# A change to a kernel

A Trainium2 kernel in raw Bass. Each change is traced through the code before it is run; then its result is given, and at the end why.

## The inputs

From the reference program:

~~~python
D_MODEL = 2048
BATCH = 1
SEQ = 256
DEPTH = 1
HEAD_DIM = 128
NSA_HEADS = 8
NSA_KV_HEADS = 2
CMP_LEN = 32
CMP_STRIDE = 16
CMP_HIDDEN = 2 * HEAD_DIM
SEL_BLOCK = 64
SEL_TOP_N = 16
NSA_WINDOW = 512
NSA_Q_CHUNK = 64
SWA_HEADS = 8
SWA_KV_HEADS = 2
SWA_WINDOW = 128
MOBA_HEADS = 8
MOBA_KV_HEADS = 2
MOBA_BLOCK = 256
MOBA_TOP_K = 3
MOBA_Q_CHUNK = 16
BAND_BLOCK = 128
N_BUCKETS = 32
BUCKET_MAX_DIST = 128
TOTAL_HEADS = NSA_HEADS + SWA_HEADS + MOBA_HEADS
N_BRANCHES = 3
MIX_WIDTH = NSA_HEADS * HEAD_DIM
D_FF = 4 * D_MODEL
RMS_EPS = 1e-6
NEG_INF = -1e30
FORCE_SCORE = 1e30
TINY = 1e-30
SPLIT_POINTS = tuple(int(v) for v in np.cumsum(SPLIT_SIZES)[:-1])
D_IN = sum(SPLIT_SIZES)
DEPTH_2 = 2
GRID_W = 64
CTX_LEN = 256
Q_BLOCK = 128
ROPE_BASE = 10000.0
EPS = 1e-6
NEG_INF_2 = -1e30
A_HEADS = 8
A_QK_DIM = 64
A_V_DIM = 128
B_HEADS = 8
B_KV_HEADS = 2
WINDOW = 128
NBAND = (WINDOW + Q_BLOCK - 1) // Q_BLOCK
PAD = NBAND * Q_BLOCK
BAND = (2 * NBAND + 1) * Q_BLOCK
D_V = 128
def setup_inputs(seed=0):
    out = dict(first_inputs(seed))
    for name, value in second_inputs(seed + 1).items():
        if name != "x":
            out[name + "_2"] = value
    return out
def setup_inputs(seed=0):
    import zlib
    import numpy as np
    out = dict(_drawn_inputs(seed))
    spreads = {}
    factors = {'cmp_pos': 5.284,
     'swa_sinks': 8.0,
     'norm_mix': 8.0,
     'norm_mlp': 3.857,
     'norm_final': 2.892,
     'b_mod_2': 8.0,
     'norm_g_2': 8.0,
     'final_g_2': 2.741,
     'a_lam_q1_2': 8.0,
     'a_lam_k1_2': 8.0,
     'a_lam_q2_2': 7.866,
     'a_lam_k2_2': 5.105,
     'a_sub_g_2': 8.0,
     'b_sink_2': 8.0,
     'c_q_g_2': 8.0,
     'c_k_g_2': 8.0,
     'd_q_a_g_2': 8.0,
     'd_kv_a_g_2': 8.0,
     'd_w_q_b_2': 4.755}
    for name, (base, spread) in spreads.items():
        noise = np.random.default_rng([zlib.crc32(name.encode()), seed]).standard_normal(out[name].shape)
        drawn = base * np.exp(spread * noise) if base else spread * noise
        out[name] = jnp.asarray(drawn.astype(out[name].dtype))
    for name, factor in factors.items():
        out[name] = (out[name] * factor).astype(out[name].dtype)
    return out
~~~

## The kernel

This version passes the check below. Parts that the changes do not touch are left out, as marked.

~~~python
from contextlib import ExitStack
import numpy as np
import concourse.bass as bass
from concourse import mybir
F32 = mybir.dt.float32
F32R = mybir.dt.float32r
ACT = mybir.ActivationFunctionType
ALU = mybir.AluOpType
AX = mybir.AxisListType
P = 128
DM = 2048
KT = DM // P
SEQ = 256
CTX = 256
HD = 128
G = 512
CH = 1024
# ... lines 18 to 20 left out
NM = 3 * DM // P
RAWS, SPLITS = 8, 4
# ... lines 23 to 26 left out
SCALE = HD ** -0.5
BUCKETS = 32
LAM_INIT = 0.2
class Step:
    def __init__(self, chunks, tiles, lhs, evac, width=G, wtiles=2):
# ... lines 32 to 38 stand in the diff
            out += [(self, c)] + self.mods.get(c, [])
        return out
class RowStep(Step):
    pass
class Stage:
    def __init__(self, steps):
        self.steps, self.hooks = steps, {}
    def hook(self, engine, step, c, f):
        self.hooks.setdefault((engine, step, c), []).append(f)
    def run_hooks(self, engine, step, c, eng):
        for f in self.hooks.get((engine, step, c), ()):
            f(eng)
# ... lines 51 to 53 left out
        self.raw = {}
# ... lines 55 to 58 left out
def count_stages(stages):
    total, raw = {"relu2": 1}, []
    for st in stages:
# ... lines 62 to 90 left out
        st.upto = dict(total)
# ... lines 92 to 96 left out
        self.sink, self.coeff, self.add, self.gate = sink, coeff, add, gate
def two_blocks(nc, A, C, out):
    ctx = ExitStack()
    with ctx:
        here = [nc.sbuf_base + (-nc.sbuf_base) % 64]
        fence = ctx.enter_context(nc.sbuf_tensor("fence", [P, (nc.sbuf_bytes_remaining - 256) // 4], F32))
        def place(name, shape, offset, dt=F32):
            return nc.alloc_sbuf_tensor_at(name, shape, dt, offset=offset)
# ... lines 105 to 111 left out
        def sem(name):
            return ctx.enter_context(nc.semaphore(name))
        def dram(name, shape):
            return nc.dram_tensor(name, shape, F32, kind="Internal").ap()
        raw = sb("raw", [P, RAWS, CH])
        w_hi = sb("w_hi", [P, SPLITS, CH], F32R)
        w_lo = sb("w_lo", [P, SPLITS, CH], F32R)
        act_hi_at, act_lo_at = take(32768), take(32768)
        a_hi = place("a_hi", [P, 8192], act_hi_at, F32R)
        a_lo = place("a_lo", [P, 8192], act_lo_at, F32R)
        XR = sb("XR", [P, 2, DM])
        CX_AT = take(16384)
        CX = place("CX", [P, 2, DM], CX_AT)
        MIX = CX
        stage_at = take(8192)
        stage = place("stage", [P, 4, G], stage_at)
        ident = sb("ident", [P, P])
# ... lines 129 to 142 left out
        AHI, ALO = (act_hi_at, act_hi_at + 32768), (act_lo_at, act_lo_at + 32768)
        acc = ctx.enter_context(nc.psum_tensor("acc", [P, 8, G], F32))
# ... lines 145 to 147 left out
        MODP = dram("MODP", (4, DM))
# ... lines 149 to 164 left out
            def f(part, kt, tt):
                o = off + kt * T + tt * P
                return (a_hi, a_lo)[part][:, o:o + P]
            return f
        def wcols(W, k0, n0, width=G, nk=2):
            return W.rearrange("(k p) n -> p k n", p=P)[:, k0:k0 + nk, n0:n0 + width]
        def group(W, n0, tiles, lhs, evac, kts=KT, k0=0, width=G):
# ... lines 172 to 188 left out
            def f(part, kt, tt):
                o = off + (tt - t0) // 2 * half + kt * 256 + (tt - t0) % 2 * P
                return (a_hi, a_lo)[part][:, o:o + P]
# ... lines 192 to 199 left out
        stages = {}
# ... lines 201 to 213 left out
            def f(kt):
                o = which * 1024 + kt * 30
                return cmp_v[:, o:o + 32]
# ... lines 217 to 219 left out
        cmp_rows_of = [RowStep([w1chunk(w, c) for c in range(8)], [(5 + 2 * w, 0)], lhs_cmp(w),
# ... lines 221 to 241 left out
        def in2_group(j):
# ... lines 243 to 245 left out
            row, scale = (j * G, 0.125 if j < 2 else 1.0) if j < 4 else ((j - 2) * G, SCALE)
# ... lines 247 to 249 left out
        def tokens(t, kt):
            return t[:, :].rearrange("p (s k t) -> p k s t", s=2, t=256)[:, kt]
# ... lines 252 to 272 left out
        out3_back.goes_on = True
# ... lines 274 to 288 left out
        NQ = len(vecs.pieces)
# ... lines 290 to 294 left out
        for q, (i, c) in enumerate(sorted(gate_spots)):
            stages["in3"].steps[i].mods.setdefault(c, []).append((gate_vec, KT + q))
        spots = [("qkv", i, c) for i in range(1, 10) for c in range(8)] + [("qkv_end", 0, c) for c in range(8)] + \
                [("gates_a", i, c) for i in range(2) for c in range(8)]
        late = [("branch", i, c) for i in range(3, 12) for c in range(4)] + \
               [("out1", i, c) for i in range(4) for c in range(8)] + [("mlp", i, c) for i in range(32) for c in range(8)]
# ... lines 301 to 310 stand in the diff
        for n, (i, c) in enumerate(cmp_spots):
            stages["gates_a"].steps[i].mods.setdefault(c, []).append((cmp_rows_of[n // 8], n % 8))
        raw_users = count_stages([stages[n] for n in order])
        setup_gp = sem("setup_gp")
        landed = [sem(f"landed{i}") for i in range(RAWS)]
        hi_ready, lo_ready = sem("hi_ready"), sem("lo_ready")
        w_used, row_used = sem("w_used"), sem("row_used")
        silu_th = sem("silu_th")
        acc_done = [sem(f"acc_done{b}") for b in range(4)]
        acc_free = [sem(f"acc_free{b}") for b in range(5)]
        stored = [sem(f"stored{b}") for b in range(5)]
        stage_bufs = [stage[:, b, :] for b in range(4)]
# ... lines 323 to 325 left out
        mc, ct, ones = sb("mc", [P, 2, 2, NM]), sb("ct", [P, KT, 2]), sb("ones", [P, 32])
# ... lines 327 to 329 left out
        SCR = (scr_at, nc.sbuf_usable_end - 64)
# ... lines 331 to 339 left out
        prod_g = place("prod_g", [P, 4, G], SCR[0] + 16384)
        prod3, gbc3 = place("prod3", [P, 2, G], CX_AT), place("gbc3", [P, DM], CX_AT + 4096)
        lanes = [place("lanes_a", [P, 2, CH], CX_AT), place("lanes_b", [P, 2, CH], SCR[0] + 16384 + (-SCR[0]) % 32),
                 place("lanes_c", [P, 2, CH], SCR[0] + 8192 + (-SCR[0]) % 32)]
        bias_row = [place("bias_row_a", [P, CH], CX_AT + 8192),
# ... lines 345 to 359 stand in the diff
            elif isinstance(s, RowStep):
                eng.wait_ge(row_used, s.row[len(s.chunks) - 1] + 1)
            else:
                eng.wait_ge(w_used, s.no[len(s.chunks) - 1] + 1)
        def sp_chunk(sp, g, c):
            n = g.raw[c]
            if n >= RAWS:
                user, m = raw_users[n - RAWS]
                if user == "split":
                    sp.wait_ge(lo_ready, m + 1)
                elif user == "row":
                    sp.wait_ge(row_used, m + 1)
                elif user == "gate":
                    sp.wait_ge(gate_done, m + 1)
                else:
                    sp.wait_ge(vec_ctx, m + 1)
                    sp.wait_ge(vec_x, m + 1)
            if isinstance(g, Matvec):
                sp.dma_start(raw[:, n % RAWS, :], g.chunk(c)).then_inc(landed[n % RAWS], 16)
            else:
                dst = raw[:, n % RAWS, 0:g.wtiles * g.width].rearrange("p (k n) -> p k n", k=g.wtiles)
                sp.dma_start(dst, g.chunks[c]).then_inc(landed[n % RAWS], 16)
# ... lines 382 to 398 left out
        def lanes_of(j):
            return lanes[0] if j == 1 else lanes[1 + j % 2]
# ... lines 401 to 407 left out
        def vec_begin(dve, j):
# ... lines 409 to 411 left out
            if j >= 2:
                dve.wait_ge(lanes_out, j - 1)
# ... lines 414 to 429 left out
        def gate_add(dve, q):
            n, k, lane_g = gate_vec.raw[q], q % KT, lanes_g[q // KT]
            dve.wait_ge(landed[n % RAWS], 16 * (n // RAWS + 1))
            x = raw[:, n % RAWS, :]
            if k == 0:
                nc.vector.tensor_scalar(lane_g[:, :], x, ct[:, 0, 1:2], None, ALU.mult).then_inc(gate_done, 1)
                return
# ... lines 437 to 462 stand in the diff
                pool.wait_ge(vec_x, KT * (j - 1) + 1)
            else:
                nc.gpsimd.memset(bias_of(j)[:, :], 0.0).then_inc(bias_zero, 1)
                pool.wait_ge(bias_zero, (0, 2, NQ - 1).index(j) + 1)
            layer, c = (0, j * CH) if j < 6 else (1, (j - 6) * CH)
            pool.dma_start(bias_of(j)[0:1, :], A["b_mod_2"][layer:layer + 1, c:c + CH]).then_inc(bias_in, 16)
# ... lines 469 to 491 stand in the diff
                dve.wait_ge(vec_ctx, KT * (j + 1))
# ... lines 493 to 500 stand in the diff
            dve.wait_ge(part_turned, n + 1)
# ... lines 502 to 508 stand in the diff
            for i in range(4):
                last = nc.scalar.activation(quad[where][:, i, :], part[where][32 * i:32 * i + 32, :], ACT.Copy,
# ... lines 511 to 517 stand in the diff
            nc.vector.tensor_reduce(total[where][:, :], quad[where][:, :, :].rearrange("p i n -> p n i"), AX.X, ALU.add)\
              .then_inc(lanes_added, 1)
            if j in (4, 5):
                dve.wait_ge(lanes_added, j + 1)
                if j == 5:
                    dve.wait_ge(rows_put, 32)
                nc.vector.transpose(gate_rows[:, :], total[where][:, :]).then_inc(rows_turned, 1)
# ... lines 525 to 531 stand in the diff
            if j in (4, 5):
                act.wait_ge(rows_turned, j - 3)
# ... lines 534 to 561 stand in the diff
            n, pairs = s.no[c], len(s.tiles) * s.wtiles
            upto = pairs if upto is None else upto
            if first == 0:
                pe.wait_ge(lo_ready, n + 1)
                if s.need:
                    s.need(pe, c)
            for i in range(first, upto):
                (bank, tt), k = s.tiles[i // s.wtiles], i % s.wtiles
                if c == 0 and k == 0 and s.fill[bank]:
                    pe.wait_ge(acc_free[bank], s.fill[bank])
                o = acc[:, bank, 0:s.width]
                kt = c * s.wtiles + k
                wh = w_hi[:, n % SPLITS, k * s.width:(k + 1) * s.width]
                wl = w_lo[:, n % SPLITS, k * s.width:(k + 1) * s.width]
                end = kt == len(s.chunks) * s.wtiles - 1 and s.evac["kind"] != "half"
                if s.turned:
                    o = acc[:, bank, :].rearrange("p (s t) -> p s t", s=2)
                    wh, wl = [x[:, tt * P:(tt + 1) * P] for x in (wh, wl)]
                    nc.tensor.matmul(o, wh, tokens(a_hi, kt), start=kt == 0, stop=False)
                    nc.tensor.matmul(o, wh, tokens(a_lo, kt), start=False, stop=False)
                    last = nc.tensor.matmul(o, wl, tokens(a_hi, kt), start=False, stop=end)
                    if end and bank in s.done:
                        last.then_inc(acc_done[bank], 1)
                    continue
                nc.tensor.matmul(o, s.lhs(0, kt, tt), wh, start=kt == 0 and not s.goes_on, stop=False)
                nc.tensor.matmul(o, s.lhs(0, kt, tt), wl, start=False, stop=False)
                last = nc.tensor.matmul(o, s.lhs(1, kt, tt), wh, start=False, stop=end)
                if end and bank in s.done:
# ... lines 590 to 600 stand in the diff
                pe.wait_ge(landed[r % RAWS], 16 * (r // RAWS + 1))
                if c == 0 and s is cmp_rows_of[0]:
                    pe.wait_ge(cmp_there, 1)
                elif c == 0 and s.fill.get(bank):
                    pe.wait_ge(acc_free[bank], s.fill[bank])
            for k in range(first, upto):
                kt, w = c * s.wtiles + k, s.width
                j = 32 * (kt % 4)
                last = nc.tensor.matmul(acc[j:j + 32, bank, 0:w], s.lhs(kt), raw[:, r % RAWS, k * w:(k + 1) * w],
                                        start=kt < 4, stop=kt >= len(s.chunks) * s.wtiles - 4)
            if upto == s.wtiles:
                last.then_inc(row_used, 1)
# ... lines 613 to 626 left out
        def pe_stream(pe, st):
            prev = None
            for i, s in enumerate(st.steps):
                for c in range(len(s.chunks)):
# ... lines 631 to 643 stand in the diff
                    if c == 3 and prev is not None and prev.evac["kind"] == "relu2":
                        pe_hidden(pe, prev)
                prev = s
# ... lines 647 to 658 left out
        def act_evac(act, s, tiles=None):
# ... lines 660 to 693 left out
        def dve_silu(dve, s, first=0, upto=4):
# ... lines 695 to 700 left out
        def dve_evac(dve, s, tiles=None):
# ... lines 702 to 706 left out
            for bank, tt in tiles or s.tiles:
# ... lines 708 to 711 left out
                    nc.vector.scalar_tensor_tensor(out=x, in0=acc[:, bank, :], scalar=e["scale"], in1=x,
                                                   op0=ALU.mult, op1=ALU.add).then_inc(acc_free[bank], 1)
                elif e["kind"] == "gresid":
# ... lines 715 to 717 left out
                    nc.vector.tensor_tensor(t, acc[:, bank, :], g, ALU.mult).then_inc(acc_free[bank], 1)
                    dve.wait_ge(acc_free[bank], s.fill[bank] + 1)
                    nc.vector.tensor_tensor(x, x, t, ALU.add).then_inc(gres_tmp, 1)
                else:
# ... lines 722 to 725 left out
                    nc.vector.scalar_tensor_tensor(out=dst, in0=gate_t[:, s.nth % 2, tt, :], scalar=1.0,
                                                   in1=acc[:, bank, :], op0=ALU.add, op1=ALU.mult)\
                      .then_inc(acc_free[bank], 1)
                    dve.wait_ge(acc_free[bank], s.fill[bank] + 1)
# ... lines 730 to 733 left out
            if e["kind"] == "branch":
                dve.wait_ge(branch_tmp, 2 * (s.nth + 1))
        LATE = ("qkv", "gates_a", "branch", "out1", "mlp", "out3")
# ... lines 737 to 742 stand in the diff
                if s is not None and i:
                    split(eng, s, 0)
                elif done is not None and done.front is not None:
                    if which == "dve":
# ... lines 747 to 754 left out
                if s is not None:
                    for g, c in s.order():
# ... lines 757 to 760 left out
                        if g is gate_vec:
                            if which == "dve":
                                gate_add(eng, c)
                            continue
                        if isinstance(g, RowStep):
                            continue
                        if c >= s.ahead:
# ... lines 768 to 774 stand in the diff
            stream(act, st, split_hi, act_evac, act_hidden, "act")
        def dve_stream(dve, st):
            stream(dve, st, split_lo, dve_evac, dve_hidden, "dve")
        def pool_store(pool, s):
            e = s.evac
            for bank, tt in s.tiles:
                pool.wait_ge(acc_free[bank], s.fill[bank] + 1)
# ... lines 782 to 836 left out
        class Prep:
# ... lines 838 to 847 left out
            def dst(self, t, tt, b):
                _, slot, k0 = tt
# ... lines 850 to 879 left out
        fd_tr, fd_hi, fd_lo, fd_cp = sem("fd_tr"), sem("fd_hi"), sem("fd_lo"), sem("fd_cp")
        feed_count, fd_copies = {"u": 0}, {"n": 0}
        class Feed:
# ... lines 883 to 898 left out
            def turned(self, eng, u):
                eng.wait_ge(fd_tr, self.u0 + u + 1)
            def ready(self, pe, u):
                pe.wait_ge(fd_lo, self.u0 + u + 1)
# ... lines 903 to 905 left out
            def halves(self, u):
                (pair, c), o = self.units[u], self.whole(u).start
                for k in range(2):
                    kt = 2 * c + k
                    yield (slice(o + 256 * k, o + 256 * k + 256), slice(256 * k, 256 * k + 256),
                           self.gain(pair)[:, kt:kt + 1], self.shift and self.shift(pair)[:, kt:kt + 1])
            def hi(self, act, u):
# ... lines 913 to 915 left out
                else:
                    for dst, src, g, t in self.halves(u):
                        if self.shift is None:
                            last = nc.scalar.activation(a_hi[:, dst], acc[:, self.bank(u), src], ACT.Copy, scale=g)
                        else:
                            nc.scalar.activation(acc[:, self.bank(u), src], acc[:, self.bank(u), src],
                                                 ACT.Identity, bias=t, scale=g).then_inc(fd_cp, 1)
# ... lines 923 to 926 left out
                last.then_inc(fd_hi, 1)
            def lo(self, dve, u):
                dve.wait_ge(fd_hi, self.u0 + u + 1)
# ... lines 930 to 932 left out
                else:
                    for dst, src, g, _ in self.halves(u):
                        last = nc.vector.scalar_tensor_tensor(out=a_lo[:, dst], in0=acc[:, self.bank(u), src], scalar=g,
# ... lines 936 to 942 stand in the diff
                            return self.ready(pe, 0)
                        if u == 1 and fed:
                            last(pe)
                            self.turn(pe, 2)
                        for x in ([0, 1] if u == 0 and not begun else [2] if u == 1 and late else []) + \
                                ([u + 2] if u + 2 < self.n and (u or not late) else []):
                            if x == u + 2 and (u or not late):
                                self.ready(pe, u)
# ... lines 951 to 957 stand in the diff
                    if u < fed or u in apart:
                        continue
                    stages[st].hook("act", i, c, lambda act, u=u: self.hi(act, u))
                    stages[st].hook("dve", i, c, lambda dve, u=u: self.lo(dve, u))
# ... lines 962 to 996 left out
        V_MIX, V_MLP, V_ZERO, V_NG, V_CTX, V_X = 0, 1, 2, 3, 4, 6
# ... lines 998 to 1018 left out
        o_done, e_done, at_saved, at_ss, at_rs = s("o_done"), s("e_done"), s("saved"), s("ss"), s("rs")
# ... lines 1020 to 1046 left out
        class Region:
            def __init__(self, passes, stage, shares, jb, tbanks, obanks, pb, pt, free, other=None):
# ... lines 1049 to 1055 left out
                where = []
# ... lines 1057 to 1065 left out
                ends, total = [], sum(w for _, w in where)
                for _, w in where:
                    ends.append((ends[-1] if ends else 0) + whole * w / total)
                at, used = 0, 0
# ... lines 1070 to 1086 left out
                first, last = {}, {}
# ... lines 1088 to 1105 left out
                begun = [0]
# ... lines 1107 to 1360 left out
            def join(self, dve, link, p, u):
                w, v = p.units[u], p.u0 + u
                st, first = at_st[:, v % 8, :], self.pb[:, v % self.npb, 0:w.keys]
# ... lines 1364 to 1369 left out
            def dve(self, dve):
                link = links["dve"]
                self.split(dve, split_lo, self.lo_at, -1)
                for p in self.passes:
# ... lines 1374 to 1389 left out
                    for j in range(1, p.J if p.exact is None else 0, 2):
                        dve.wait_ge(j_done, p.j0 + j + 1)
                        srcs, dst, scale = p.jobs[j]
# ... lines 1393 to 1484 left out
        def setup_act_loads(act):
            act.dma_start(gain_t[0:KT, :], A["norm_mix"][0].rearrange("(k p) -> k p", p=P)).then_inc(gains_in, 16)
            for dst, src in ((onehot_t[:, :], C["onehot"]), (relb_t[:, :], A["rel_bias"]), (bmask_t[:, :], C["bmask"])):
                act.dma_start(dst, src).then_inc(setup_in, 16)
        def setup_pool_loads(pool):
            rows = [A["c_ctx_2"], A["c_2"][0], A["norm_mlp"][0], A["norm_g_2"][0], A["norm_g_2"][1]]
# ... lines 1491 to 1497 left out
        def setup_gpsimd(pool):
# ... lines 1499 to 1502 left out
            nc.gpsimd.memset(ident[:, :], 0.0).then_inc(setup_gp, 1)
            pool.wait_ge(setup_gp, 1)
            nc.gpsimd.affine_select(out=ident[:, :], in_=ident[:, :], compare_op=ALU.not_equal, fill=1.0, base=0,
                                    pattern=[[-1, P]], channel_multiplier=1).then_inc(setup_gp, 1)
            pool.wait_ge(setup_gp, 2)
# ... lines 1508 to 1515 stand in the diff
            nc.scalar.activation(vec[:, V_MIX, :], acc[:, 7, 0:KT], ACT.Copy).then_inc(gain_ok, 1)
            act.wait_ge(gain_ok, 1)
        def setup_pe(pe):
            pe.wait_ge(gain_ok, 1)
            pe.wait_ge(setup_in, 16 * FIRST_LOADS)
            pe.wait_ge(setup_gp, 2)
            pe.wait_ge(setup_more, 16 * MORE_LOADS)
            nc.tensor.transpose(acc[:, 4, 0:6 * KT], gain_t[:, :], ident[0:6 * KT, 0:6 * KT]).then_inc(gain_tr, 1)
            nc.tensor.matmul(acc[0:24, 7, :], relb_t[:, :], onehot_t[:, :], start=True, stop=True)\
              .then_inc(brev_mm, 1)
        def setup_act(act):
            act.wait_ge(gain_tr, 2)
            nc.scalar.activation(cv[:, :, :].rearrange("p k v -> p v k"),
                                 acc[:, 4, KT:3 * KT].rearrange("p (v k) -> p v k", v=2), ACT.Copy).then_inc(cons_ok, 1)
            nc.scalar.activation(vec[:, V_MLP, :], acc[:, 4, 3 * KT:4 * KT], ACT.Copy).then_inc(cons_ok, 1)
            nc.scalar.activation(vec[:, V_NG:V_NG + 3:2, :], acc[:, 4, 4 * KT:6 * KT].rearrange("p (v k) -> p v k", v=2),
                                 ACT.Copy).then_inc(cons_ok, 1)
            act.wait_ge(cons_ok, 3)
            nc.scalar.activation(ct[:, :, :], cv[:, :, :], ACT.Tanh, scale=0.5).then_inc(silu_t, 1)
# ... lines 1535 to 1569 left out
        row = lambda i: vec[:, i, :]
        one = lambda n: [(0, c) for c in range(n)]
        x_rows = lambda pair, t, kt: XR[:, t, kt * P:(kt + 1) * P]
        f1 = Feed(one(8), [0], x_rows, lambda pair: row(V_MIX))
# ... lines 1574 to 1580 left out
        def added(pe, n):
            s_ = stages["out1"].steps[n]
            for bank, _ in s_.tiles:
                pe.wait_ge(acc_free[bank], s_.fill[bank] + 1)
# ... lines 1585 to 1591 stand in the diff
            pe.wait_ge(e_done, at1.passes[0].u0 + at1.passes[0].U)
            if u:
                pe.wait_ge(tc_done, at1.passes[-1].u0 + at1.passes[-1].U)
        f2.need = first_heads
# ... lines 1596 to 1603 left out
        def s4_act(act, tt):
            s_ = stages["out1"].steps[3]
            bank = s_.tiles[tt][0]
            act.wait_ge(acc_free[bank], s_.fill[bank] + 1)
# ... lines 1608 to 1615 left out
        def ctx_read(eng):
            wide = stages["in3"].steps[1]
# ... lines 1618 to 1634 left out
        def square(act, src, col, junk, scale=1.0):
# ... lines 1636 to 1747 left out
        f6.need = o2_need
# ... lines 1749 to 1807 left out
        stages["out2"].hook("dve", 0, 7, lambda dve: dve.wait_ge(gbc_in, 32))
# ... lines 1809 to 1824 left out
        f7 = Feed([(1, c) for c in range(8)] + [(0, c) for c in range(8)], [0, 4096],
                  lambda pair, t, kt: rows7[kt // 4 % 2][:, t, kt % 4 * P:(kt % 4 + 1) * P], mod_gain, mod_shift(1))
        def out2_rows(dve, r):
            pair, j = (1, 0)[r // 4], r % 4
# ... lines 1829 to 1835 stand in the diff
                x = (CX, XR)[pair][:, t, j * G:(j + 1) * G]
                nc.vector.tensor_scalar(rows7[r % 2][:, t, :], x, roots[:, 8 + 2 * pair + t:9 + 2 * pair + t], None,
                                        ALU.mult).then_inc(rw_ready, 1)
# ... lines 1839 to 1843 left out
            stages["in3_low"].hook("dve", 0, 2 + t, lambda dve, t=t: dve_evac(dve, stages["out2"].steps[3], stages["out2"].steps[3].tiles[2 + t:3 + t]))
# ... lines 1845 to 1901 left out
        def cmp_dve_blocks(dve, w):
            link = links["dve"]
            for kv in range(2):
# ... lines 1905 to 1907 left out
                pos = posT[:, w * 32:w * 32 + 1]
# ... lines 1909 to 1963 left out
        ga, gb = stages["gates_a"], stages["gates_b"]
        stages["qkv_end"].hook("pe", 0, 6, cmp_pe_prep)
        stages[spots[63][0]].hook("dve", *spots[63][1:], cmp_dve_zero)
        ga.hook("dve", 0, 0, cmp_dve_rows)
# ... lines 1968 to 1974 stand in the diff
        gb.hook("act", 0, 3, cmp_act_tanh)
        gb.hook("dve", 0, 3, cmp_dve_gelu)
        gb.hook("pe", 0, 4, cmp_pe_turn)
# ... lines 1978 to 2110 left out
        def passA(it):
# ... lines 2112 to 2114 left out
            parts = U2T[0:2048, 0:SEQ].rearrange("(s i h b p) t -> p s i h b t", s=2, i=4, h=2, b=4)[:, :, it]
# ... lines 2116 to 2183 left out
            def f(dve):
                dve.wait_ge(rows_in, 16 * p.rows_end)
                if p is passes2[4]:
                    dve.wait_ge(t_done, before.u0 + before.U)
                work(dve, links["dve"], p)
                dve.sem_inc(at_shaped, 1)
            before.parts[10 if p is passes2[4] else 9] = [f]
        for before, p in zip(passes2, passes2[1:]):
            shape_ahead(p, before)
            def need(sp, p=p, before=before):
                sp.wait_ge(at_shaped, p.no)
                sp.wait_ge(s_done, before.u0)
                if p in passes2[5:]:
                    sp.wait_ge(at_saved, 16 * passes2[3].saves_end)
# ... lines 2198 to 2202 left out
        B3 = passes2[7]
# ... lines 2204 to 2221 left out
        B3.parts[2] = [lambda dve: o2_gate(dve, 0)]
        B3.parts[6] = [lambda dve: o2_gate(dve, 1)]
        B3.turns = {8: [(f6, 0)], 9: [(f6, 1)], 10: [(f6, 2)]}
# ... lines 2225 to 2239 left out
        pb3, pt3 = ar("pb3", [P, 3, G]), ar("pt3", [P, 2, 4, P])
# ... lines 2241 to 2251 left out
        def turn_pairs(link, x, o, h, cs, part=(0, 6)):
# ... lines 2253 to 2304 left out
                def f(dve):
                    turn_pairs(link, qC[:, t:t + 1, :, :], 0, 64, (csC[:, 0, t:t + 1, :], csC[:, 1, t:t + 1, :]))
# ... lines 2307 to 2379 left out
        C0, C1, D0, D1, D2, D3 = passes3
# ... lines 2381 to 2388 left out
        f9.need = out3_need
        def front_need(pe, c):
            f9.ready(pe, max(c, 3))
        out3_front.need = front_need
# ... lines 2393 to 2399 left out
        C0.pool_parts[4] = [C1.roots]
        C1.pool_parts[4] = [lambda pool: last_gate(pool)]
        C1.parts[5] = D0.shape[0:1]
        C1.parts[6] = D0.shape[1:2]
        for p, after, at in ((D0, D1, 2), (D1, D2, 4), (D2, D3, 4)):
# ... lines 2405 to 2409 left out
        for p, first in ((D0, []), (D1, []), (D2, [(f9, 4)]), (D3, [(f9, 5)])):
            p.turned_first = first
        def spread(first, mid, end, U):
            return [first] * 3 + [mid] * (U - 3) + [end] * 2
        at3 = Region(passes3, stages["rest3"],
# ... lines 2415 to 2421 stand in the diff
        lq = place("lq", [P, 4, 768], xn_at + 16384)
        def p8_pool(pool):
            wait_stored(pool, "in3_low")
            pool.wait_ge(fd_lo, f7.u0 + f7.n)
# ... lines 2426 to 2476 left out
        for tt in range(2):
# ... lines 2478 to 2547 left out
        def _(sp):
            first = stages["qkv0"].steps[0]
# ... lines 2550 to 2718 left out
        pos = np.arange(SEQ)
# ... lines 2720 to 2749 left out
~~~

## The check

Each version is built for the chip and then run in the instruction-level simulator with its race detector on. The run must end, and the outputs must be finite and agree with the reference within bounds. A version can fail by a data race, a semaphore race, a deadlock, NaN or inf, wrong values, a read of memory that it has not written, or a refusal by the build. The simulator fills memory that was never written with NaN and refuses most reads of bytes that still belong to an earlier tile. The race detector takes semaphore waits and drains, with what follows from them, as order. Queue order serves between TensorE's matmuls and transposes, except in the row-tile case below; on another engine it does not order a compute instruction's write after an earlier compute instruction's read, whatever the distance. It also counts as data races, when nothing orders them, two engines on one PSUM bank and 32-partition quadrant, reads included; two matmuls from different row tiles of one tiling mode into one bank and quadrant; and two Pool instructions in which different Q7 cores both read or both write the same 16 partitions, the cores being counted from each operand's start partition. A wait on an engine's compute instruction covers its earlier compute instructions. Most reads of SBUF or PSUM bytes last written under another tensor's name are refused, padding included.

## Change 1, to the kernel above

~~~diff
--- before.py
+++ after.py
@@ -32,7 +32,7 @@
         self.chunks, self.tiles, self.lhs, self.evac = chunks, tiles, lhs, evac
         self.width, self.wtiles, self.mods = width, wtiles, {}
         self.ahead, self.goes_on, self.need, self.front = 1, False, None, None
-        self.raw, self.row, self.fill, self.turned = {}, {}, {}, False
+        self.raw, self.row, self.fill, self.turned, self.opens = {}, {}, {}, False, None
     def order(self):
         out = []
         for c in range(len(self.chunks)):
@@ -301,10 +301,7 @@
         ends = [("in2", 1, c) for c in (0, 1, 2, 3, 4, 5, 5, 6, 7, 7)] + [("in2", 2, c) for c in (0, 1, 1, 2, 3, 4)]
         vec_spots = [spots[40 * j + 1 + 5 * i // 2] for j in range(2) for i in range(KT)] + [late[1 + 4 * i] for i in range(KT)] + \
                     [late[76 + 36 * j + 9 * i // 4] for j in range(6) for i in range(KT)] + ends
-        sum_spots = [spots[49], spots[95], late[63]] + [late[76 + 36 * j + 37] for j in range(6)] + [("in2", 2, 5)]
-        keep_spots = [spots[55], ("gates_b", 0, 0), late[67]] + [late[76 + 36 * j + 43] for j in range(6)] + [("in2", 2, 7)]
-        sum_wide = [(spots, 42, 4), (spots, 83, 4), (late, 63, 2)] + [(late, 76 + 36 * j + 37, 4) for j in range(6)] + \
-                   [([("in2", 2, 5)], 0, 1)]
+        sum_wide = [(spots, 42), (spots, 83), (late, 63)] + [(late, 76 + 36 * j + 37) for j in range(6)]
         for q, (name, i, c) in enumerate(vec_spots):
             stages[name].steps[i].mods.setdefault(c, []).append((vecs, q))
         cmp_spots = [divmod(3 + c, 8) for c in range(10)] + [(1, 5 + c // 2) for c in range(6)]
@@ -345,15 +342,14 @@
                     place("bias_row_b", [P, CH], SCR[0] + 24576 + (-SCR[0]) % 32),
                     place("bias_row_c", [P, CH], SCR[0] + (-SCR[0]) % 32)]
         lanes_g = [place("lane_g0", [P, CH], SCR[0] + 29696), place("lane_g1", [P, CH], CX_AT + 11776)]
-        keep_g = [place("keep_g0", [P, G], SCR[0] + 33792), place("keep_g1", [P, G], CX_AT + 11776)]
+        PB3_AT = ALO[0] + 8192
         gate_done, gate_sum, gate_kept, gate_out = sem("gate_done"), sem("gate_sum"), sem("gate_kept"), sem("gate_out")
         rows_put = sem("rows_put")
         ct_ready, bias_in, bias_zero = sem("ct_ready"), sem("bias_in"), sem("bias_zero")
         vec_ctx, vec_x = sem("vec_ctx"), sem("vec_x")
-        lanes_done, lanes_out = sem("lanes_done"), sem("lanes_out")
+        lanes_out = sem("lanes_out")
         part_turned, part_added, quads_put, lanes_added, rows_turned = (
             sem("part_turned"), sem("part_added"), sem("quads_put"), sem("lanes_added"), sem("rows_turned"))
-        WIDE = tuple(range(NQ - 1))
         def wait_done(eng, s, bank):
             if bank in s.done:
                 eng.wait_ge(acc_done[bank], s.done[bank] + 1)
@@ -437,26 +433,42 @@
             dve.wait_ge(gate_done, q)
             nc.vector.scalar_tensor_tensor(out=lane_g[:, :], in0=x, scalar=ct[:, k, 1:2], in1=lane_g[:, :],
                                            op0=ALU.mult, op1=ALU.add).then_inc(gate_done, 1)
-        def gate_lanes(pe, j):
-            pe.wait_ge(gate_done, KT * (j + 1))
-            if j == 0:
-                pe.wait_ge(e_done, B3.u0 + B3.U)
-            else:
-                pe.wait_ge(gate_kept, 1)
-            for h in range(2):
-                last = nc.tensor.matmul(acc[32 * h:32 * h + 32, 7, :], ones[:, 0:32], lanes_g[j][:, h * G:(h + 1) * G],
-                                        start=True, stop=True)
-            last.then_inc(gate_sum, 1)
-        def gate_keep(act, j):
-            act.wait_ge(gate_sum, j + 1)
-            nc.scalar.activation(keep_g[j][0:64, :], acc[0:64, 7, :], ACT.Copy).then_inc(gate_kept, 1)
+        gate_turn = [[stage[:, b, :] for b in range(2)], [place(f"gate_turn{b}", [P, G], PB3_AT + 2048 * b) for b in range(2)]]
+        gate_at = [stage_at + 4096, PB3_AT + 4096]
+        gate_part = [place(f"gate_part{i}", [P, 32], o) for i, o in enumerate(gate_at)]
+        gate_quad = [place(f"gate_quad{i}", [32, 4, 32], o + 128) for i, o in enumerate(gate_at)]
+        gate_total = [place(f"gate_total{i}", [32, 32], o + 640) for i, o in enumerate(gate_at)]
+        gate_row = [place(f"gate_row{i}", [32, 32], o + 768) for i, o in enumerate(gate_at)]
+        gate_turned, gate_quads, gate_added = sem("gate_turned"), sem("gate_quads"), sem("gate_added")
+        def gate_half(dve, j, h):
+            if h == 0:
+                dve.wait_ge(gate_done, KT * (j + 1))
+            t = gate_turn[j][h]
+            nc.vector.transpose(t[:, :], lanes_g[j][:, h * G:(h + 1) * G]).then_inc(gate_turned, 1)
+            dve.wait_ge(gate_turned, 2 * j + h + 1)
+            nc.vector.tensor_reduce(gate_part[j][:, 16 * h:16 * h + 16], t[:, :].rearrange("p (b r) -> p b r", r=32), AX.X,
+                                    ALU.add).then_inc(gate_sum, 1)
+        def gate_move(act, j):
+            act.wait_ge(gate_sum, 2 * (j + 1))
+            for i in range(4):
+                last = nc.scalar.activation(gate_quad[j][:, i, :], gate_part[j][32 * i:32 * i + 32, :], ACT.Copy)
+            last.then_inc(gate_quads, 1)
+        def gate_total_row(dve, j):
+            dve.wait_ge(gate_quads, j + 1)
+            nc.vector.tensor_reduce(gate_total[j][:, :], gate_quad[j][:, :, :].rearrange("p i n -> p n i"), AX.X, ALU.add)\
+              .then_inc(gate_added, 1)
+            dve.wait_ge(gate_added, j + 1)
+            nc.vector.transpose(gate_row[j][:, :], gate_total[j][:, :]).then_inc(gate_kept, 1)
+        def gate_put(act, j):
             act.wait_ge(gate_kept, j + 1)
-            act.dma_start(MODP[0:1, j * CH:(j + 1) * CH].rearrange("a (h n) -> (a h) n", h=2), keep_g[j][0:64:32, :])\
-                .then_inc(gate_out, 16)
-        stages["out2"].hook("pe", 3, 1, lambda pe: gate_lanes(pe, 0))
-        stages["out2"].hook("act", 3, 3, lambda act: gate_keep(act, 0))
-        stages["in3_g0"].hook("pe", 0, 3, lambda pe: gate_lanes(pe, 1))
-        stages["in3_g0"].hook("act", 0, 7, lambda act: gate_keep(act, 1))
+            act.dma_start(MODP[0, j * CH:(j + 1) * CH].rearrange("(b n) -> b n", b=32), gate_row[j][:, :]).then_inc(gate_out, 16)
+        for j, (name, places) in enumerate((("out2", [(3, 1), (3, 2), (3, 3), (3, 4), (3, 5)]),
+                                            ("in3_g0", [(0, 1), (0, 2), (0, 3), (0, 5), (0, 7)]))):
+            for (i, c), engine, f in zip(places, ("dve", "dve", "act", "dve", "act"),
+                                         (lambda e, j=j: gate_half(e, j, 0), lambda e, j=j: gate_half(e, j, 1),
+                                          lambda e, j=j: gate_move(e, j), lambda e, j=j: gate_total_row(e, j),
+                                          lambda e, j=j: gate_put(e, j))):
+                stages[name].hook(engine, i, c, f)
         def vec_bias(pool, j):
             if j not in (0, 2, NQ - 1):
                 pool.wait_ge(vec_ctx, KT * (j - 1) + 1)
@@ -469,23 +481,13 @@
         def vec_beside(pool, q):
             if q % KT == 8 and q // KT not in (1, NQ - 2, NQ - 1):
                 vec_bias(pool, q // KT + 1)
-        def lanes_add(pe, j, first=0, upto=2 * CH // P):
-            if first == 0:
-                pe.wait_ge(vec_ctx, KT * (j + 1))
-                pe.wait_ge(vec_x, KT * (j + 1))
-                if j:
-                    pe.wait_ge(lanes_out, j)
-            for i in range(first, upto):
-                v, n = divmod(i, CH // P)
-                last = nc.tensor.matmul(acc[:, 4, i:i + 1], lanes_of(j)[:, v, n * P:(n + 1) * P],
-                                        ones[:, 0:1], start=True, stop=True)
-            if upto == 2 * CH // P:
-                last.then_inc(lanes_done, 1)
-        fold_at = [CX_AT + 12288 + 2048, stage_at + 4096]
+        def scratch_of(j):
+            return 0 if j < 2 else 1 if j < NQ - 1 else 2
+        fold_at = [CX_AT + 12288 + 2048, stage_at + 4096, SCR[0] + 20480]
         part = [place(f"fold_part{i}", [P, 64], o) for i, o in enumerate(fold_at)]
         quad = [place(f"fold_quad{i}", [32, 4, 64], o + 256) for i, o in enumerate(fold_at)]
         total = [place(f"fold_total{i}", [32, 64], o + 1280) for i, o in enumerate(fold_at)]
-        turn_a = place("fold_turn", [P, G], CX_AT + 12288)
+        turn_a, turn_c = place("fold_turn", [P, G], CX_AT + 12288), place("fold_turn_c", [P, 2, G], SCR[0] + 16384)
         gate_rows = place("fold_rows", [32, 64], fold_at[1] + 1536)
         def lanes_part(dve, j, q):
             if q == 0:
@@ -493,8 +495,8 @@
                 dve.wait_ge(vec_x, KT * (j + 1))
                 if j:
                     dve.wait_ge(quads_put, j)
-            n, where = 4 * j + q, int(j >= 2)
-            t = stage_bufs[q % 2] if where else turn_a[:, :]
+            n, where = 4 * j + q, scratch_of(j)
+            t = (turn_a[:, :], stage_bufs[q % 2], turn_c[:, q % 2, :])[where]
             if n:
                 dve.wait_ge(part_added, n)
             nc.vector.transpose(t, lanes_of(j)[:, q // 2, q % 2 * G:(q % 2 + 1) * G]).then_inc(part_turned, 1)
@@ -502,7 +504,7 @@
             nc.vector.tensor_reduce(part[where][:, 16 * q:16 * q + 16], t.rearrange("p (b r) -> p b r", r=32), AX.X,
                                     ALU.add).then_inc(part_added, 1)
         def lanes_quads(act, j):
-            where = int(j >= 2)
+            where = scratch_of(j)
             act.wait_ge(part_added, 4 * (j + 1))
             if j:
                 act.wait_ge(lanes_added, j)
@@ -511,7 +513,7 @@
                                             scale=0.5 if j in (4, 5) else 1.0)
             last.then_inc(quads_put, 1)
         def lanes_total(dve, j):
-            where = int(j >= 2)
+            where = scratch_of(j)
             dve.wait_ge(quads_put, j + 1)
             if j:
                 dve.wait_ge(lanes_out, j)
@@ -525,7 +527,7 @@
         def lanes_put(act, j):
             act.wait_ge(lanes_added, j + 1)
             layer, c = (0, 8 * j) if j < 6 else (1, 8 * (j - 6))
-            cols = total[int(j >= 2)][:, :].rearrange("p (v n q) -> p v n q", v=2, q=4)
+            cols = total[scratch_of(j)][:, :].rearrange("p (v n q) -> p v n q", v=2, q=4)
             for q in range(4):
                 last = nc.scalar.activation(mc[32 * q:32 * q + 32, layer, :, c:c + 8], cols[:, :, :, q], ACT.Copy)
             last.then_inc(lanes_out, 1)
@@ -534,28 +536,18 @@
                 for v in range(2):
                     act.dma_start(MODF[0, v, (j - 4) * CH:(j - 3) * CH].rearrange("(b n) -> b n", b=32),
                                   gate_rows[:, 32 * v:32 * v + 32]).then_inc(rows_put, 16)
-        def lanes_keep(act, j):
-            act.wait_ge(lanes_done, 1)
-            layer, c = (0, 8 * j) if j < 6 else (1, 8 * (j - 6))
-            nc.scalar.activation(mc[:, layer, :, c:c + 8], acc[:, 4, 0:16].rearrange("p (v n) -> p v n", v=2), ACT.Copy,
-                                 scale=0.5 if j in (4, 5) else 1.0)\
-              .then_inc(lanes_out, 1)
-        beside = {}
-        for j, ((name, i, c), (name2, i2, c2)) in enumerate(zip(sum_spots, keep_spots)):
-            if j in WIDE:
-                places, at, _ = sum_wide[j]
+        for j in range(NQ):
+            if j == NQ - 1:
+                parts = [("in2", 2, 5), ("in2", 2, 5), ("in2", 2, 6), ("in2", 2, 6)]
+                ends_ = [("in2", 2, 7)] * 3
+            else:
+                places, at = sum_wide[j]
                 step = 1 if j in (1, 2) else 2
-                for q in range(4):
-                    name, i, c = places[at + step * q]
-                    stages[name].hook("dve", i, c, lambda dve, j=j, q=q: lanes_part(dve, j, q))
-                for n, engine, f in ((8, "act", lanes_quads), (9, "dve", lanes_total), (11, "act", lanes_put)):
-                    name, i, c = places[at + n]
-                    stages[name].hook(engine, i, c, lambda eng, f=f, j=j: f(eng, j))
-                continue
-            places, at, wide = sum_wide[j]
-            for m in range(wide):
-                beside[places[at + m]] = (j, 16 // wide * m, 16 // wide * (m + 1))
-            stages[name2].hook("act", i2, c2, lambda act, j=j: lanes_keep(act, j))
+                parts, ends_ = [places[at + step * q] for q in range(4)], [places[at + n] for n in (8, 9, 11)]
+            for q, (name, i, c) in enumerate(parts):
+                stages[name].hook("dve", i, c, lambda dve, j=j, q=q: lanes_part(dve, j, q))
+            for (name, i, c), engine, f in zip(ends_, ("act", "dve", "act"), (lanes_quads, lanes_total, lanes_put)):
+                stages[name].hook(engine, i, c, lambda eng, f=f, j=j: f(eng, j))
         def pe_chunk(pe, s, c, first=0, upto=None):
             if isinstance(s, RowStep):
                 return pe_rows(pe, s, c, first, upto)
@@ -590,11 +582,35 @@
                     last.then_inc(acc_done[bank], 1)
             if upto == pairs:
                 last.then_inc(w_used, 1)
-        def pe_chunk_and_lanes(pe, s, c, j, first, upto):
-            pairs = len(s.tiles) * s.wtiles
-            for i in range(pairs):
-                pe_chunk(pe, s, c, i, i + 1)
-                lanes_add(pe, j, first + (upto - first) * i // pairs, first + (upto - first) * (i + 1) // pairs)
+        def product(s, kt, bank, tt, w, part, start=False):
+            if s.turned:
+                return nc.tensor.matmul(acc[:, bank, :].rearrange("p (s t) -> p s t", s=2), w[:, tt * P:(tt + 1) * P],
+                                        tokens((a_hi, a_lo)[part], kt), start=start, stop=False)
+            return nc.tensor.matmul(acc[:, bank, 0:s.width], s.lhs(part, kt, tt), w, start=start, stop=False)
+        def pe_chunk_high_first(pe, s, c):
+            n = s.no[c]
+            pairs = [(bank, tt, k) for bank, tt in s.tiles for k in range(s.wtiles)]
+            pe.wait_ge(hi_ready, n + 1)
+            if s.need:
+                s.need(pe, c)
+            for bank, tt, k in pairs:
+                if c == 0 and k == 0 and s.fill[bank]:
+                    pe.wait_ge(acc_free[bank], s.fill[bank])
+                kt = c * s.wtiles + k
+                product(s, kt, bank, tt, w_hi[:, n % SPLITS, k * s.width:(k + 1) * s.width], 0,
+                        start=kt == 0 and not s.goes_on)
+                if not s.opens or c:
+                    product(s, kt, bank, tt, w_hi[:, n % SPLITS, k * s.width:(k + 1) * s.width], 1)
+            if s.opens and c == 0:
+                s.opens(pe)
+                for bank, tt, k in pairs:
+                    product(s, k, bank, tt, w_hi[:, n % SPLITS, k * s.width:(k + 1) * s.width], 1)
+            pe.wait_ge(lo_ready, n + 1)
+            for bank, tt, k in pairs:
+                last = product(s, c * s.wtiles + k, bank, tt, w_lo[:, n % SPLITS, k * s.width:(k + 1) * s.width], 0)
+            last.then_inc(w_used, 1)
+        def high_first(s, c):
+            return c < len(s.chunks) - 1 and s.ahead == 1 and (c or len(s.tiles) == 2)
         def pe_rows(pe, s, c, first=0, upto=None):
             upto, r, (bank, _) = s.wtiles if upto is None else upto, s.raw[c], s.tiles[0]
             if first == 0:
@@ -631,13 +647,13 @@
                     if st.name == "mlp" and s.evac["kind"] == "resid" and s.evac["n"] == 0 and c in (0, 6):
                         pe.wait_ge(hl_done, prev.nth + (0 if c == 0 else 1))
                     st.run_hooks("pe_pre", i, c, pe)
-                    if (st.name, i, c) in beside:
-                        pe_chunk_and_lanes(pe, s, c, *beside[(st.name, i, c)])
-                    elif s.front is not None and c >= s.front:
+                    if s.front is not None and c >= s.front:
                         first = len(s.tiles) // 2 * s.wtiles
                         for c1 in range(c, len(s.chunks)) if c == s.front else ():
                             pe_chunk(pe, s, c1, 0, first)
                         pe_chunk(pe, s, c, first)
+                    elif high_first(s, c):
+                        pe_chunk_high_first(pe, s, c)
                     else:
                         pe_chunk(pe, s, c, 4 if c < s.ahead > 1 else 0)
                     st.run_hooks("pe", i, c, pe)
@@ -737,6 +753,7 @@
         def stream(eng, st, split, evac, hidden, which):
             steps = st.steps
             if not st.split:
+                st.run_hooks(which, 0, 0, eng)
                 split(eng, steps[0], 0)
             for i, s in enumerate(steps + [None]):
                 done = steps[i - 1] if i else None
@@ -768,7 +785,8 @@
                             split(eng, s, c)
                         if later and c == 2:
                             evac(eng, done)
-                        st.run_hooks(which, i, c, eng)
+                        if st.split or i or c:
+                            st.run_hooks(which, i, c, eng)
                         if c == 6 and i and steps[i - 1].evac["kind"] == "relu2":
                             hidden(eng, steps[i - 1])
         def act_stream(act, st):
@@ -936,7 +954,7 @@
                                                               in1=a_hi[:, dst].bitcast(F32), op0=ALU.mult,
                                                               op1=ALU.subtract)
                 last.then_inc(fd_lo, 1)
-            def beside(self, pos, need=None, early={}, begun=False, fed=0, last=None, apart=(), late=False):
+            def beside(self, pos, need=None, early={}, begun=False, fed=0, last=None, apart=(), late=False, opens=False):
                 for u in range(self.n):
                     def pre(pe, u=u):
                         if u == 0 and fed:
@@ -951,7 +969,13 @@
                             if need:
                                 need(pe, x)
                             self.turn(pe, x)
-                        self.ready(pe, u)
+                            if opens and u == 0:
+                                for _ in range(8):
+                                    nc.tensor.transpose(acc[:, 4, 0:P], ident[:, :], ident[:, :])
+                        if u or not opens:
+                            self.ready(pe, u)
+                        else:
+                            pe.wait_ge(fd_hi, self.u0 + 1)
                     st, i, c = pos[u]
                     stages[st].hook("pe_pre", i, c, pre)
                     st, i, c = early.get(u, pos[u])
@@ -1508,8 +1532,10 @@
             setup_pool_loads(pool)
             vec_bias(pool, 0)
         def first_gain_pe(pe):
+            pe.wait_ge(setup_gp, 2)
+            for _ in range(10):
+                nc.tensor.transpose(acc[:, 4, 0:P], ident[:, :], ident[:, :])
             pe.wait_ge(gains_in, 16)
-            pe.wait_ge(setup_gp, 2)
             nc.tensor.transpose(acc[:, 7, 0:KT], gain_t[0:KT, :], ident[0:KT, 0:KT]).then_inc(gain_tr, 1)
         def first_gain_act(act):
             act.wait_ge(gain_tr, 1)
@@ -1585,7 +1611,8 @@
         gains_in, x_in = sem("gains_in"), [sem(f"x_in{i}") for i in range(5)]
         def x_there(pe, u):
             pe.wait_ge(x_in[u if u < 2 else u // 2 + 1], 16)
-        f1.beside([("qkv0", 0, c) for c in range(8)], x_there, late=True)
+        f1.beside([("qkv0", 0, c) for c in range(8)], x_there, late=True, opens=True)
+        stages["qkv0"].steps[0].opens = lambda pe: f1.ready(pe, 0)
         def heads_done(pe):
             pe.wait_ge(e_done, at1.passes[-1].u0 + at1.passes[-1].U)
         def first_heads(pe, u):
@@ -1829,7 +1856,7 @@
             if j == 0:
                 dve.wait_ge(rt_pow, 4 + r // 4)
             if r == 1:
-                dve.wait_ge(gate_sum, 1)
+                dve.wait_ge(gate_sum, 2)
             if r >= 2:
                 f7.turned(dve, 2 * (r - 2) + 1)
             for t in range(2):
@@ -1968,7 +1995,9 @@
         ga.hook("dve", 0, 1, lambda dve: cmp_dve_blocks(dve, 0))
         ga.hook("dve", 0, 2, lambda dve: cmp_dve_blocks(dve, 1))
         for n, (i, c) in enumerate(cmp_spots):
-            ga.hook("pe", i, c, lambda pe, n=n: pe_rows(pe, cmp_rows_of[n // 8], n % 8))
+            if n % 2:
+                ga.hook("pe", i, c, lambda pe, n=n: pe_rows(pe, cmp_rows_of[n // 8], n % 8 - 1))
+                ga.hook("pe", i, c, lambda pe, n=n: pe_rows(pe, cmp_rows_of[n // 8], n % 8))
         gb.hook("act", 0, 1, cmp_act_copy)
         gb.hook("pe", 0, 1, cmp_pe_add)
         gb.hook("dve", 0, 2, cmp_dve_inner)
@@ -2415,7 +2444,8 @@
                      [(3, 5, 6, spread(5.2, 5.2, 5.2, 8)), (1, 3, 4, spread(2.8, 2.8, 2.8, 8)),
                       (1, 3, 4, spread(3.3, 3.3, 3.3, 4)), (1, 2.5, 2.5, spread(2.2, 2.2, 2.2, 4)),
                       (1, 1.5, 2.5, spread(1.4, 1.4, 1.4, 4)), (1, 1.5, 2, spread(0.9, 0.9, 0.9, 4))],
-                     (6, 7), (6,), (7,), pb3, pt3, lambda pe: pe.wait_ge(gate_kept, 2))
+                     (6, 7), (6,), (7,), pb3, pt3, lambda pe: None)
+        C0.act_parts["rows", 0] = [lambda act: act.wait_ge(gate_out, 32)]
         p8_in, p8_ss, p8_rs = (sem(n) for n in ("p8_in", "p8_ss", "p8_rs"))
         lr = place("lr", [P, 4, 768], xn_at)
         gq, gk = place("gq", [P, 512], xn_at + 12288), place("gk", [P, 256], xn_at + 14336)
~~~

### Trace

1. The hunks in order.
   - `Step` gains `opens`.
   - `sum_spots` and `keep_spots` go. `sum_wide` keeps nine entries.
   - `keep_g` and `lanes_done` go. `PB3_AT = ALO[0] + 8192` is added.
   - The gate sums leave PE bank 7 for DVE transposes and reduces, with scratch in `stage` (j=0) and at `PB3_AT` (j=1). Semaphores: `gate_turned`, `gate_sum`, `gate_quads`, `gate_added`, `gate_kept`, `gate_out`.
   - The last vector piece leaves PE bank 4 for a third scratch, `turn_c` and `fold_at[2]`, in SCR.
   - `pe_chunk_high_first` replaces `pe_chunk` for most chunks.
   - `stream` runs the (0,0) hooks of a stage without `split` before its first split.
   - `Feed.beside` gains `opens`, with dummy transposes into bank 4. `first_gain_pe` gains ten more.
   - `out2_rows` waits `gate_sum` 2. Compressed rows are issued in pairs. The at3 `free` wait becomes nothing, and `C0.act_parts` waits `gate_out` 32.

2. Gate arithmetic. The transpose works on 32x32 blocks, so `t[32i+a, 32b+r]` is `lane[32i+r, 32b+a]`. The reduce over r gives `part[32i+a, b]`, for b = 0..15 at h=0 and 16..31 at h=1. `gate_quad[a,i,b]` gathers the four partition groups and `gate_total[a,b]` sums them. The last transpose gives `gate_row[b,a]`, which is column 32b+a. The DMA view `(b n) -> b n` with b=32 puts it at j*1024+32b+a. The values are right.

3. Gate counts. j=0: `gate_done` 16, `gate_turned` 1 then 2, `gate_sum` 2, `gate_quads` 1, `gate_added` 1, `gate_kept` 1, `gate_out` 16. j=1 ends at 32, 4, 4, 2, 2, 2, 32. Each read follows a wait on its producer. Within a j the DVE reduce of half 0 and transpose of half 1 touch different `t` buffers. All columns of `gate_part` are written before ACT reads them. Each counter has one incrementing engine, except the DMA's. Counts close.

4. Does `out2_rows`' `gate_sum` wait block DVE on itself? The second increment comes from DVE at out2 (3,2). `out2_rows` at j=0 waits `rt_pow`, a row norm that needs all column groups of out2, the last of which is step 3. The r=1 call therefore belongs after step 3, and the wait finds a count already issued.

5. Scratch sizes. `gate_part` is 128 bytes, `gate_quad` 512 from +128, `gate_total` 128 from +640, `gate_row` 128 from +768, ending at 896. In `stage` this lies in buffer 2 (4096 to 6144), and `gate_turn` fills buffers 0 and 1. At PB3 the turns take 0 to 4096 and the rest ends at 4992, inside the 6144 bytes of `[P, 3, G]`. No overlap within the set.

6. Who next writes buffer 2 while the `gate_row0` DMA may still be reading? The Trainium skill says DMA completion is known only from the full semaphore increment, so a later ACT or DVE store into `stage` needs `gate_out` 16 behind it. No added line gives that wait to `in3_low`'s evacuation. The evacuation's own lines are left out, so its buffer and waits cannot be settled. `gate_rows` already sends DMAs from this same buffer before in2's stores, and the wait covering those is also in unshown lines. This stays an open risk of a data race.

7. The PB3 scratch lies in `a_lo`, bytes 8192 to 13184. Does in3_g0 or in3 read there while DVE transposes at (0,1)? `gate_half(1)` waits only `gate_done` 32, DVE's own count. DVE's evacuations wait `acc_done` or `w_used` of the steps that DVE itself evacuates, which orders those steps' finished PE reads; the steps of in3 are not among them. Which half in3_g0 reads is in left-out lines. Later `pb3` writes are covered on ACT by `act.wait_ge(gate_out, 32)`, which follows every gate step. Open, smaller than step 6.

8. Last vector piece, j=9 if NQ is 10 (160 spots over KT=16). `lanes_of(9)` is `lanes_c`, SCR+8192 to 16384 plus alignment. `turn_c` is SCR+16384 to 20480, and the fold scratch 20480 to 22016, inside old `lanes_b`. `lanes_b` last served j=8, whose reads end before `quads_put` 9, which `lanes_part(9, 0)` waits. If SCR[0] were not a multiple of 32, the printed offsets would put the end of `lanes_c` up to 28 bytes into `turn_c`. SCR's base is left out, but `here` starts at a multiple of 64 and the takes shown are multiples of 64, so zero slip is likely.

9. j=9 hooks: parts at in2 (2,5),(2,5),(2,6),(2,6), ends at (2,7). ACT runs quads then put, and DVE runs total between: quads waits `part_added` 40, total waits `quads_put` 10, put waits `lanes_added` 10. No cycle. The last vector chunk is (2,4), before (2,5). `lanes_out` still reaches 10.

10. `pe_chunk_high_first`. For c=0 each bank waits `acc_free`, then k=0 opens with `start`. The hi*lo products follow, then `lo_ready`, then the w_lo products, and `w_used` after the last. `high_first` excludes the final chunk, so `stop` and `acc_done` stay in `pe_chunk`. Each zero region is cleared once, by the first matmul of its bank. `lo_ready` previously also covered DVE's earlier `a_lo` writes. Now `a_lo` is read after `hi_ready` alone. Feeds wait `fd_lo` in `ready`, and the MLP waits `hl_done` at c 0 and 6. The printed producers are covered.

11. `opens` on qkv0. `pre` waits only `fd_hi`, and a_hi products run. Then `s.opens` waits `f1.ready(pe, 0)` before any `a_lo` product. This needs `high_first` at c=0, so two tiles: SEQ 256 gives two, with `ahead` 1. Unit 2's turn at u=1 comes after that wait, so bank reuse keeps its order.

12. Dummy transposes write bank 4 after turns 0 and 1. A feed bank equal to 4, or `setup_act` still reading bank 4, would collide. `Feed.bank` and the `setup_pe` placement are left out. In `first_gain_pe` the ident read follows `setup_gp` 2, and bank 4 has no reader yet. The later `setup_pe` transpose follows in PE order.

13. (0,0) hooks before the first split. `f1.hi(0)` waits `fd_tr` from PE `pre`, which needs `x_in` and no split, so there is no cycle. A (0,0) hook waiting on PE work after chunk 0 would hang. `cmp_dve_rows`' PE preparation is in qkv_end, an earlier stage. The remaining hooks are left out.

14. Row pairs: n = 1, 3, ..., 15 issue rows n-1 and n, sixteen in all, with n=7 and 15 closing each group. Each row is delayed by one spot at most, against a ring of eight raw slots. The in-order loads cannot fill the ring behind one held row.

15. at3's empty `free`: the old wait guarded bank 7 against `gate_keep`'s read. No gate touches bank 7 now, so the removal matches the removed access.

16. Forecast. No printed line fails. First among the risks is an unordered `stage` or `a_lo` overwrite (steps 6 and 7), then a bank 4 collision (12), then a hook hang (13). The riskiest new access with a printed closing is the a_hi-first opening of qkv0, closed by `s.opens(pe)`. A pass is somewhat likelier than a data race.

Verdict before the run: it passes the check (chance of passing: 57 in 100).

### Result

The version failed with a data race.

~~~text
RaceCondition: Single-core race (core 0)
WRITE(stage_56) without proper synchronization with prior op READ(gate_row0_95) that updates gate_out to 16, but this WRITE only waited on gate_out >= 0. The prior op is SDMA packets on HWDGE queue of Activation (qActDynamicHW) engines 0,1,2,3,4,5,6,7,8,9,10,11,12,13,14,15 (#9 on engine 0).
Prior Instruction I-23211 : ACT DMACopy wait:S[gate_kept]>=1 out=[dt.float32@MODP_set:[[32, 32], [1, 32]]] in=[dt.float32@gate_row0_95_set:[[32, 32], [1, 32]]] queue=qActDynamicHW mode=Copy oob_is_err=True cce_op=AluOpType.bypass single_packet=False ant_dge_precooked=True  update:S[gate_out]+=16
Current Instruction I-23310 : ACT Activation wait:S[stored2]>=320 out=[dt.float32@stage_56_set+1024:[[2048, 128], [1, 512]]] in=[dt.float32@acc_set+1024:[[4096, 128], [1, 512]], 0, 1, 0] func=ActivationFunctionType.Copy  update:S[acc_free2]++1
~~~

## Trying a fix

Step 6 found this. Instruction I-23211 is `gate_put` for j=0, reading `gate_row0` at `stage_at + 4096 + 768`. I-23310, an ACT copy from bank 2, writes that buffer with `stored2` 320 as its own printed wait and no wait on `gate_out` before it. A repair can put `gate_out` 16 between them; waiting in `gate_put` does so wherever the left-out evacuation stands.

~~~diff
--- before.py
+++ after.py
@@ -463,4 +463,5 @@
             act.wait_ge(gate_kept, j + 1)
             act.dma_start(MODP[0, j * CH:(j + 1) * CH].rearrange("(b n) -> b n", b=32), gate_row[j][:, :]).then_inc(gate_out, 16)
+            act.wait_ge(gate_out, 16 * (j + 1))
         for j, (name, places) in enumerate((("out2", [(3, 1), (3, 2), (3, 3), (3, 4), (3, 5)]),
                                             ("in3_g0", [(0, 1), (0, 2), (0, 3), (0, 5), (0, 7)]))):
~~~

Both row DMAs finish before ACT goes on, at 16 and then 32, so the later ACT write of `stage` is ordered after the read. The DMA needs nothing that ACT issues later, so no cycle arises, and no space or count changes. A DVE writer of `stage`, or the second scratch set in `a_lo` against left-out reads of in3, could still show a race that the first fault hid. A pass is likelier than that. Chance of passing: 71 in 100.

The patched version passed the check.

The run bears out the missing `gate_out` wait as the cause and shows no second fault in the simulator; the patched version was not run on a chip. The patch cures the race but orders more than the reported pair needs: ACT now also waits in `gate_put` for j=1, where `C0.act_parts` already waits for 32. Whether anything before `C0.act_parts` needs the j=1 wait rests on left-out lines. One wait for 16 between the j=0 DMA and the evacuation would order that pair.

## Why change 1 failed

The rule comes from the message and from the Trainium skill's page on DMA: only the full completion increment shows that a DMA has finished, and issuing it from ACT does not order ACT's later compute instructions after it. Before the change the gate DMA read `keep_g[0]` at `SCR[0] + 33792`, outside `stage`, so the evacuation had no such read to wait for. A chip could be harmed: a late DMA would send evacuated data into `MODP` as the gate row. How often that would happen was not measured.

The trace in hindsight. Step 6 named the pair, then left it open: "its buffer and waits cannot be settled". It set beside it `gate_rows`, whose later cover it had not seen, and step 16 ranked the risk first but still forecast a pass. The printed code went further. The old source lay apart from `stage`, so unchanged evacuation code had no reason to wait on `gate_out`. The diff adds just one wait on it, 32, in at3. `stored` and `stage_bufs` are declared together, and by its name `stored` likely counts the ordinary stores, not the gate DMA. A new DMA reader of a shared staging buffer with no added wait was the finding, and a data race should have been the forecast.

The lines behind the other risks, in steps 7, 12 and 13 (the `a_lo` scratch, bank 4, a hook hang), are unchanged in the patched version, which passed. They were not faults there, though the j=1 wait may also order a later write of the `a_lo` scratch after its DMA.

To carry over. When a change moves a DMA's source into a buffer that compute instructions refill, find what orders the next write after that DMA's full increment, such as a wait by the writing engine, or one that reaches it through other waits. If the change adds none and the old source lay elsewhere, a race is likely unless an existing wait already covers the write, even when the writer is the issuing engine.
